# A change to a kernel

A Trainium2 kernel in raw Bass. Each change is traced through the code before it is run; then its result is given, and at the end why.

## The inputs

From the reference program:

~~~python
D_MODEL = 1024
BATCH = 1
SEQ = 256
DEPTH = 2
GRID_W = 64
CTX_LEN = 256
N_MIXERS = 4
EPS = 1e-6
ROPE_THETA = 10000.0
Q_BLOCK = 128
FNET_GROUPS = 8
FNET_GROUP_DIM = D_MODEL // FNET_GROUPS
DIFF_HEAD_DIM = 64
DIFF_HEADS = D_MODEL // (2 * DIFF_HEAD_DIM)
HGRN_EXPAND = 128
HGRN_HEADS = D_MODEL // HGRN_EXPAND
HGRN_HEAD_V = D_MODEL // HGRN_HEADS
HGRN_FORGET_DIM = HGRN_HEADS * HGRN_EXPAND
HGRN_CHUNK = 64
GQA_HEAD_DIM = 128
GQA_Q_HEADS = D_MODEL // GQA_HEAD_DIM
GQA_KV_HEADS = 2
GQA_GROUP = GQA_Q_HEADS // GQA_KV_HEADS
D_FF = -(-8 * D_MODEL // (3 * 256)) * 256
N_FNET_LAYERS = len(range(0, DEPTH, N_MIXERS))
N_DIFF_LAYERS = len(range(1, DEPTH, N_MIXERS))
N_HGRN_LAYERS = len(range(2, DEPTH, N_MIXERS))
N_GQA_LAYERS = len(range(3, DEPTH, N_MIXERS))
DEPTH_2 = 1
D_MIX = D_MODEL
D_LRU = D_MIX // 2
LRU_HEADS = 8
LRU_HEAD_DIM = D_LRU // LRU_HEADS
CONV_WIDTH = 4
LRU_C = 8.0
D_GLA = D_MIX - D_LRU
GLA_HEADS = 4
GLA_DV = D_GLA // GLA_HEADS
TOP_K = 2
def setup_inputs(seed=0):
    out = dict(first_inputs(seed))
    for name, value in second_inputs(seed + 1).items():
        if name != "x":
            out[name + "_2"] = value
    return out
def setup_inputs(seed=0):
    import zlib
    import numpy as np
    out = dict(_drawn_inputs(seed))
    spreads = {}
    factors = {'diff_q_gain': 3.458,
     'diff_k_gain': 4.78,
     'lru_br_2': 18.485,
     'lru_bi_2': 3.961,
     'gla_ba_2': 8.0,
     'b_coarse_2': 8.0,
     'b_fine_2': 8.0,
     'diff_subln_gain': 2.671}
    for name, (base, spread) in spreads.items():
        noise = np.random.default_rng([zlib.crc32(name.encode()), seed]).standard_normal(out[name].shape)
        drawn = base * np.exp(spread * noise) if base else spread * noise
        out[name] = __import__('jax').numpy.asarray(drawn.astype(out[name].dtype))
    for name, factor in factors.items():
        out[name] = (out[name] * factor).astype(out[name].dtype)
    return out
~~~

## The kernel

This version passes the check below. Parts that the changes do not touch are left out, as marked.

~~~python
import math
from contextlib import ExitStack
import numpy as np
import concourse.bass as bass
from concourse import mybir
F32 = mybir.dt.float32
F32R = mybir.dt.float32r
I32 = mybir.dt.int32
U32 = mybir.dt.uint32
ALU = mybir.AluOpType
ACT = mybir.ActivationFunctionType
AX = mybir.AxisListType.X
P = 128
D = 1024
KC = 8
L = 256
L2 = 512
# ... lines 18 to 21 left out
LAM_INIT = 0.8 - 0.6 * math.exp(-0.3 * 1)
# ... lines 23 to 56 left out
class Eng:
# ... lines 58 to 62 left out
    def wait(self, *toks):
        for t in toks:
# ... lines 65 to 72 left out
            self.q.append(lambda e, t=t: e.wait_ge(t.sem, t.val))
    def op(self, fn, deps, inc=True):
# ... lines 75 to 79 left out
        self.q.append(lambda e: fn(e).then_inc(self.sem, 1))
        return Tok(self.sem, self.n)
    def now(self):
        return Tok(self.sem, self.n) if self.n else None
# ... lines 84 to 86 left out
    def tt(self, out, a, b, op, *deps):
        return self.op(lambda e: e.tensor_tensor(out, a, b, op), deps)
    def ts(self, out, a, s1, op0, *deps):
        return self.op(lambda e: e.tensor_scalar(out, a, s1, None, op0), deps)
    def ts2(self, out, a, s1, op0, s2, op1, *deps):
        return self.op(lambda e: e.tensor_scalar(out, a, s1, s2, op0, op1), deps)
    def stt(self, out, a, s, op0, b, op1, *deps):
        return self.op(lambda e: e.scalar_tensor_tensor(out, a, s, b, op0, op1), deps)
# ... lines 95 to 102 left out
    def act(self, out, a, f, *deps, bias=0.0, scale=1.0, acc=None):
        if acc is not None:
            return self.op(lambda e: e.activation(out, a, f, bias=bias, scale=scale, accum_out=acc), deps)
        return self.op(lambda e: e.activation(out, a, f, bias=bias, scale=scale), deps)
    def mm(self, out, lhsT, rhs, start, stop, *deps, inc=False, skip=False):
        return self.op(lambda e: e.matmul(out, lhsT, rhs, start=start, stop=stop, skip_group_check=skip),
                       deps, inc)
    def tr(self, out, a, ident, *deps, inc=False):
        return self.op(lambda e: e.transpose(out, a, ident), deps, inc)
def program(nc, wblk, cols_d, cons_d, small_d, wa2_d, xin_d, dft_d, out_d):
    ctx = ExitStack()
    with ctx:
# ... lines 115 to 118 left out
        T = Eng(sem("s_pe"))
        V = Eng(sem("s_dve"))
        A = Eng(sem("s_act"))
        G = Eng(sem("s_pool"))
# ... lines 123 to 129 left out
        xT = sb("xT", [P, KC, L2])
        rst = sb("rst", [P, 2, L2])
        tmp = sb("tmp", [P, 4, L2])
# ... lines 133 to 140 left out
        def own(name, shape, dt=F32):
            g = nc.sbuf_tensor(name, shape, dt)
            held_mem.append(g)
            return g.__enter__()
        def give_back(keep=0):
            while len(held_mem) > keep:
                held_mem.pop().__exit__(None, None, None)
        whi = own("whi", [P, 2, BW], F32R)
        wlo = own("wlo", [P, 2, BW], F32R)
        hT = own("hT", [P, KC, L2])
        U = own("U", [P, 4, KC, 256])
        dft = own("dft", [P, 1280])
        yh = own("yh", [P, KC, L2], F32R)
        yl = own("yl", [P, KC, L2], F32R)
        def flatten(v):
            return v.rearrange("p a b c -> p (a b c)") if len(v.shape) == 4 else v.rearrange("p a b -> p (a b)")
        def squares(v):
            return flatten(v)[:, 0:KC * L2].rearrange("p (k n) -> p k n", k=KC)
        bank = [ctx.enter_context(nc.psum_tensor(f"bank{i}", [P, 512], F32)) for i in range(8)]
        free = [None] * 8
# ... lines 161 to 163 left out
        def take_bank():
            while avail[rr[0] % len(avail)] in held:
                rr[0] += 1
            i = avail[rr[0] % len(avail)]
            rr[0] += 1
            return i
# ... lines 170 to 176 left out
        def part(mem, off, *shape):
            n = int(np.prod(shape))
            v = mem[:, off:off + n]
            if len(shape) == 2:
                return v.rearrange("p (a b) -> p a b", a=shape[0])
            if len(shape) == 3:
                return v.rearrange("p (a b c) -> p a b c", a=shape[0], b=shape[1])
            return v
        s_in = {}
        def load(name, dst, src):
            s_in[name] = Tok(sem("s_in_" + name), 16)
            A.q.append(lambda e: e.dma_start(dst, src).then_inc(s_in[name].sem, 16))
# ... lines 189 to 191 left out
        load("dft", dft[:, :], dft_d)
# ... lines 193 to 195 left out
        t_eps = G.memset(eps, EPS)
        ident = con("ident")
        ones = con("ones")
# ... lines 199 to 202 left out
        def fetch(tag, used=BW):
            n = len(tags)
            tags.append(tag)
# ... lines 206 to 216 left out
            dst, src = ring_slots[slot][:, 0:used], wblk[n, :, 0:used]
            S.q.append(lambda e: e.dma_start(dst, src).then_inc(s_ring[slot], 16))
# ... lines 219 to 236 left out
        def split_begin():
            if plan and not going:
                tag, used = plan.pop(0)
                n = fetch(tag, used)
                going.append([tag, used, n, parts_n[0] % 2, 0, []])
                parts_n[0] += 1
        def split_piece():
# ... lines 244 to 247 left out
            r = slice(h * used // 4, (h + 1) * used // 4)
            w, hi, lo = ring_slots[slot][:, r], whi[:, j, r], wlo[:, j, r]
            t = A.act(hi, w, ACT.Copy, tok, parts_free[j])
            toks.append((G if h == 1 else V).tt(lo, w, hi.bitcast(F32), ALU.subtract, t, tok))
            going[0][4] += 1
            if h == 3:
                going.pop()
                released[n] = toks
                ahead.append((tag, j, whi[:, j, 0:used], wlo[:, j, 0:used], toks))
        def parts(tag, pieces=4):
# ... lines 258 to 261 left out
            got_tag, j, wh, wl, t = ahead.pop(0)
# ... lines 263 to 267 left out
        def mm3(out, w, x, start, stop, *deps, inc=False, swap=False, skip=False):
            T.wait(*deps)
            for n, (i, j) in enumerate(((0, 0), (0, 1), (1, 0))):
                a, b = (x[i], w[j]) if swap else (w[i], x[j])
                t = T.mm(out, a, b, start and n == 0, stop and n == 2, inc=inc and n == 2, skip=skip)
# ... lines 273 to 275 left out
        t_z = G.memset(cact[:, :, :, :], 0.0)
# ... lines 277 to 280 left out
        def ada_group(layer, cg):
            cond = cact[:, 1 if layer == 2 else 0, :, :]
            for kh in range(2):
                n, w = weights(("ada", layer, cg, kh))
                w = w.rearrange("p (k c) -> p k c", k=4)
                for g in range(4):
                    t = T.mm(bank[7][32 * g:32 * g + 32, :], cond[:, 4 * kh + g, :], w[:, g, :], kh == 0, kh == 1,
                             t_c0, t_c2, ada_rows_ok, inc=(g == 3))
                release(n, t)
            ada_flush()
            ta = A.act(arow[:, :], bank[7][:, :], ACT.Copy, t, T.now() if layer or cg else None)
            ada_rows_ok[:] = [ta]
            ada_turn.append((layer, cg, ta))
        def ada_flush():
            while ada_turn:
                layer, cg, ta = ada_turn.pop(0)
                b = take_bank()
                for j in range(4):
                    t = T.mm(bank[b][:, 2 * j:2 * j + 2], arow[:, j * P:(j + 1) * P], con("sel"), True, True, ta, free[b],
                             s_in["cons"], inc=(j == 3))
                pv = bank[b][:, 0:8].rearrange("p (c s) -> p s c", s=2)
                for s in range(1 if layer == 2 else 2):
                    o = s * 48 + cg * 4
                    free[b] = V.tt(mod[:, layer, o:o + 4], pv[:, s, :], col(f"ada{layer}", cg * 4, 4), ALU.add, t,
                                   s_in["cols"])
                    mod_tok[(layer, s, cg // 2)] = free[b]
        def modcol(layer, s, part, c):
            o = s * 48 + part * 8 + c
            return mod[:, layer, o:o + 1]
        acount = [0]
        def gain_cols(layer, s, part, gname, goff):
            o = acount[0]
            acount[0] += 8
            m = mod[:, layer, s * 48 + part * 8:s * 48 + part * 8 + 8]
            t = V.stt(amod[:, o:o + 8], m, 1.0, ALU.add, col(gname, goff, 8), ALU.mult, mod_tok[(layer, s, part)])
            return amod[:, o:o + 8], t
        def per_chunk(t_src, c):
            return t_src[c] if isinstance(t_src, dict) else t_src
        def sumsq(src, n, t_src, inv, sq, sq_free):
            guard = [V.now(), T.now()]
            b = take_bank()
            for c in range(KC):
                if c % 2:
                    ts = V.tt(sq[:, c, 0:n], src[:, c, :], src[:, c, :], ALU.mult, per_chunk(t_src, c), sq_free)
                else:
                    ts = A.act(sq[:, c, 0:n], src[:, c, :], ACT.Square, per_chunk(t_src, c), sq_free)
                t = T.mm(bank[b][:, 0:n], ones, sq[:, c, 0:n], c == 0, c == KC - 1, free[b], ts, s_in["cons"],
                         inc=(c == KC - 1))
            return rsqrt_of(bank[b][:, 0:n], rst[:, 0, 0:n], inv, t, b, guard)
        def rsqrt_of(src, dst, inv, t, b, guard=None):
            t1 = A.act(dst, src, ACT.Sqrt, t, t_eps, guard, bias=eps, scale=inv)
            free[b] = t1
# ... lines 333 to 352 stand in the diff
            return V.tt(lo, src, hi.bitcast(F32), ALU.subtract, t)
        def columns(tag, nblk, rhs, n, t_rhs, sink, first=0):
            for b in range(first, first + nblk):
                j, wh, wl, tw = parts((tag, b))
                ws = [w.rearrange("p (k c) -> p k c", k=KC) for w in (wh, wl)]
                i = None
                for m in range(2):
                    if n == L2 or m == 0:
                        i = take_bank()
                    o = 0 if n == L2 else m * n
                    for k in range(KC):
                        t = mm3(bank[i][:, o:o + n], [w[:, k, m * P:(m + 1) * P] for w in ws], [x[:, k, 0:n] for x in rhs],
                                k == 0, k == KC - 1, free[i], tw, per_chunk(t_rhs, k),
                                inc=(k == KC - 1 and (m == 1 or n == L2)))
                    if n == L2:
                        free[i] = sink(2 * b + m, bank[i][:, :], t)
                    elif m == 1:
                        free[i] = sink(b, bank[i][:, 0:2 * n].rearrange("p (m n) -> p m n", m=2), t)
                parts_free[j] = t
        def rows(tag, first, nblk, lhs, ntile, t_lhs, sink):
            for b in range(first, first + nblk):
                j, wh, wl, tw = parts((tag, b))
                ws = [w.rearrange("p (k c) -> p k c", k=KC) for w in (wh, wl)]
                for pr in range(ntile // 2):
                    i = take_bank()
                    for m in range(2):
                        tile = 2 * pr + m
                        for k in range(KC):
                            t = mm3(bank[i][:, m * 256:(m + 1) * 256], [w[:, k, :] for w in ws],
                                    [x[:, k, tile * P:(tile + 1) * P] for x in lhs], k == 0, k == KC - 1, free[i], tw,
                                    per_chunk(t_lhs, k), inc=(m == 1 and k == KC - 1), swap=True)
                    free[i] = sink(b - first, pr, bank[i][:, :].rearrange("p (m n) -> p m n", m=2), t)
                parts_free[j] = t
        def ffn(layer, n, H, t_h, hid, hsp, sil, t_mem, gate_cols, each):
            hid_tok = []
            sil_ok = {}
            for bp in range(FC // 2):
                ib = {}
                for what in range(2):
                    sl, wh, wl, tw = parts(("fin", layer, 2 * bp + what))
                    ws = [w.rearrange("p (k c) -> p k c", k=KC) for w in (wh, wl)]
                    for m in range(2):
                        i = ib[(what, m)] = take_bank()
                        for k in range(KC):
                            t = mm3(bank[i][:, 0:n], [w[:, k, m * P:(m + 1) * P] for w in ws], [x[:, k, 0:n] for x in H],
                                    k == 0, k == KC - 1, free[i], tw, per_chunk(t_h, k), inc=(k == KC - 1))
# ... lines 399 to 401 left out
                        else:
                            free[i] = V.tt(hid[:, 2 * bp + m, 0:n], sil[:, m, 0:n], bank[i][:, 0:n], ALU.mult, sil_ok[m], t, t_mem)
                            hid_tok.append(free[i])
                    parts_free[sl] = t
                each()
            done = {}
            nsp = 2 if n == L2 else 4
            hsp_free = [t_mem] * nsp
            nh = 4
            for half in range(2):
                ib = [take_bank() for _ in range(nh)]
                held.update(ib)
                hsp_tok = []
                def hid_pair(k):
                    hsp_tok.append(pair_of(hsp[:, k % nsp, 0, 0:n], hsp[:, k % nsp, 1, 0:n], hid[:, k, 0:n], hid_tok[k],
                                           hsp_free[k % nsp]))
                for kb in range(6):
# ... lines 419 to 421 left out
                    for kk in range(kn):
# ... lines 423 to 429 left out
                        for q in range(nh):
                            t = mm3(bank[ib[q]][:, 0:n], [w[:, kk, q * P:(q + 1) * P] for w in ws], hp, k == 0, k == FC - 1,
                                    free[ib[q]], tw, th_, inc=(k == FC - 1 or q == nh - 1))
                            if k == FC - 1:
                                c = half * 4 + q
                                tv = []
                                for s in range(n // L):
                                    tv.append(V.stt(xT[:, c, s * L:(s + 1) * L], bank[ib[q]][:, s * L:(s + 1) * L],
                                                    gate_cols(s, c), ALU.mult, xT[:, c, s * L:(s + 1) * L], ALU.add, t))
                                free[ib[q]] = tv
                                done[c] = tv
# ... lines 441 to 444 left out
            return done
        def everything():
            return [x for x in (T.now(), V.now(), A.now(), G.now()) if x]
        def ffn_phase(layer, n, streams, t_src, gate_cols, each):
            t_mem = everything()
            give_back(2)
            H = (own(f"Hh{layer}", [P, KC, n], F32R), own(f"Hl{layer}", [P, KC, n], F32R))
            hid = own(f"hid{layer}", [P, FC, n if n == L2 else L2])
            hsp = own(f"hsp{layer}", [P, 2 if n == L2 else 4, 2, n], F32R)
            sil = own(f"sil{layer}", [P, 2, n])
            th = norm(streams, n, t_src, squares(hid), t_mem, H, t_mem)
            return ffn(layer, n, H, th, hid, hsp, sil, t_mem + [V.now(), A.now(), T.now()], gate_cols, each)
        pending = [(1, b) for b in range(12)] + [(2, b) for b in range(12)]
        def ada_step(k=1):
            for _ in range(k):
                if pending:
                    ada_group(*pending.pop(0))
# ... lines 462 to 466 left out
        lat, cx, both = (0, L), (L, L2), (0, L2)
        th = norm([(lat, a0l, lambda c: modcol(0, 0, 0, c), t0l), (cx, a0c, lambda c: modcol(0, 1, 0, c), t0c)],
                  L2, s_in["x"], squares(U), None, hT, None)
# ... lines 470 to 472 left out
        t_sq = [V.now(), A.now(), T.now()]
        tu = {}
        cdsd = dft[:, 0:256]
        T.wait(s_in["dft"])
        for t4 in range(4):
            for g2 in range(4):
                i = take_bank()
                for m in range(2):
                    g = 2 * g2 + m
                    t = T.mm(bank[i][:, m * 256:(m + 1) * 256], hT[:, g, t4 * P:(t4 + 1) * P], cdsd, True, True,
                             free[i], th[g], inc=(m == 1))
                src = bank[i][:, :].rearrange("p (m n) -> p m n", m=2)
                dst = U[:, t4, 2 * g2:2 * g2 + 2, :]
                e = (t4 * 4 + g2) % 2
                tu[(t4, g2)] = free[i] = (A.act(dst, src, ACT.Copy, t, t_sq) if e else V.cp(dst, src, t, t_sq))
            ada_group(0, 6 + t4)
        cl = dft[:, 256:768].rearrange("p (t n) -> p t n", t=2)
        nsl = dft[:, 768:1280].rearrange("p (t n) -> p t n", t=2)
        ty = {}
        for g in range(KC):
            i = take_bank()
            for s in range(2):
                n4 = 0
                for t2 in range(2):
                    for r, f in ((0, cl), (1, nsl)):
                        t = T.mm(bank[i][:, s * L:(s + 1) * L], U[:, 2 * s + t2, g, r * P:(r + 1) * P], f[:, t2, :],
                                 n4 == 0, n4 == 3, free[i], tu[(2 * s + t2, g // 2)], inc=(s == 1 and n4 == 3))
                        n4 += 1
            free[i] = ty[g] = pair_of(yh[:, g, :], yl[:, g, :], bank[i][:, :], t)
            if g < 2:
                ada_group(0, 10 + g)
        ada_flush()
        tx = {}
        tmp_ok = {}
        def fnet_sink(c, ps, t):
            a = A.act(tmp[:, c % 4, :], ps, ACT.Identity, t, tmp_ok.get(c - 4), bias=col("fb", c))
            tx[c] = []
            for s in range(2):
                tx[c].append(V.stt(xT[:, c, s * L:(s + 1) * L], tmp[:, c % 4, s * L:(s + 1) * L], modcol(0, s, 2, c), ALU.mult,
                                   xT[:, c, s * L:(s + 1) * L], ALU.add, a, mod_tok[(0, s, 2)]))
            tmp_ok[c] = tx[c]
            return a
        columns("fnet", 4, (yh, yl), L2, ty, fnet_sink)
        a0l, t0l = gain_cols(0, 0, 4, "ng", 8)
        a0c, t0c = gain_cols(0, 1, 4, "ng", 8)
        tx = ffn_phase(0, L2, [(lat, a0l, lambda c: modcol(0, 0, 3, c), t0l), (cx, a0c, lambda c: modcol(0, 1, 3, c), t0c)],
                       tx, lambda s, c: modcol(0, s, 5, c), lambda: ada_step(1))
        ada_step(24)
        ada_flush()
        a1l, t1l = gain_cols(1, 0, 1, "ng", 16)
        a1c, t1c = gain_cols(1, 1, 1, "ng", 16)
        t_ffn = everything()
        give_back(2)
        H = (own("Hh", [P, KC, L2], F32R), own("Hl", [P, KC, L2], F32R))
        att = own("att", [P, 14336])
        th = norm([(lat, a1l, lambda c: modcol(1, 0, 0, c), t1l), (cx, a1c, lambda c: modcol(1, 1, 0, c), t1c)],
                  L2, tx, part(att, 0, KC, L2), t_ffn, H, t_ffn)
        t_ffn = t_ffn + everything()
        lr = sml("lamrow").rearrange("p (a b) -> p a b", a=4)
        tl = V.tt(tiny[:, 0:64], lr[:, 0, :], lr[:, 1, :], ALU.mult, s_in["small"])
        tl2 = V.tt(tiny[:, 64:128], lr[:, 2, :], lr[:, 3, :], ALU.mult, s_in["small"])
        tl = V.red(lcol[:, 0:2], tiny[:, 0:128].rearrange("p (a b) -> p a b", a=2), ALU.add, tl, tl2)
        tl = A.act(lcol[:, 2:4], lcol[:, 0:2], ACT.Exp, tl)
        tl = V.tt(lcol[:, 4:5], lcol[:, 3:4], lcol[:, 2:3], ALU.subtract, tl)
        t_nlam = V.ts(lcol[:, 5:6], lcol[:, 4:5], -LAM_INIT, ALU.add, tl)
        nlam = lcol[:, 5:6]
        t_sg = V.ts(lcol[:, 6:7], col("sg"), 1.0 - LAM_INIT, ALU.mult, s_in["cols"])
        sgc = lcol[:, 6:7]
        qT = part(att, 0, KC, L)
        kT = part(att, 2048, KC, L2)
        vt = part(att, 6144, 4, D)
        WT = part(att, 10240, 2, 4, L)
        sq = part(att, 10240, 4, L2)
        pbuf = part(att, 12288, 2, 2, L2)
        oT = tmp.rearrange("p a (b n) -> p (a b) n", b=2)
        bd64 = con("bd64")
        perm = con("perm")
        cosd = con("cos").rearrange("p (m n) -> p m n", m=2)
        sind = con("sin").rearrange("p (m n) -> p m n", m=2)
        q_ok, k_ok, v_ok = {}, {}, []
        pend = []
        def head_norm(view, gname, t, n):
            j = pend_n[0] % 2
            pend_n[0] += 1
            tq = G.tt(sq[:, j, :].rearrange("p (m n) -> p m n", m=n), view, view, ALU.mult, t, sq_ok[j])
            b = take_bank()
            tm = T.mm(bank[b][:, :], bd64, sq[:, j, :], True, True, free[b], tq, inc=True)
            sq_ok[j] = tm
            r = rst[:, j, :]
            t2 = rsqrt_of(bank[b][:, :], r, 1.0 / 64, tm, b, rst_ok[j])
            t3 = V.stt(view, view, col(gname), ALU.mult, r.rearrange("p (m n) -> p m n", m=n), ALU.mult, t2, t)
            rst_ok[j] = t3
            return t3
        def rope(view, t):
            b = take_bank()
            pv = bank[b][:, :].rearrange("p (m n) -> p m n", m=2)
            tm = T.mm(pv, perm, view, True, True, free[b], t, inc=True)
# ... lines 570 to 572 left out
            t1 = V.tt(sv, pv, sind, ALU.mult, tm, sq_ok[j])
            free[b] = t1
            t2 = G.tt(view, view, cosd, ALU.mult, tm)
            t3 = G.tt(view, view, sv, ALU.add, t1, t2)
# ... lines 577 to 583 left out
        def q_sink(b, ps, t):
            v = qT[:, 2 * b:2 * b + 2, :]
            ta = A.act(v, ps, ACT.Copy, t, t_ffn)
            later.append(("q", b, ta))
            flush(1)
            return ta
        def k_sink(c, ps, t):
            ta = A.act(kT[:, c, :], ps, ACT.Copy, t, t_ffn)
            later.append(("k", c, ta))
            flush(1)
            return ta
        def flush(keep):
            while len(later) > keep:
                what, i, ta = later.pop(0)
                if what == "q":
                    v = qT[:, 2 * i:2 * i + 2, :]
                    t = head_norm(v, "qg", ta, 2)
                    later2.append(("q", i, t))
                else:
                    v = kT[:, i, :].rearrange("p (m n) -> p m n", m=1)
                    t = head_norm(v, "kg", ta, 1)
                    k_ok[i] = t
                    if i % 2:
                        later2.append(("k", i, [t, k_ok[i - 1]]))
                while len(later2) > min(keep, 1):
                    rope_one()
        def rope_one():
            what, i, t = later2.pop(0)
            if what == "q":
                q_ok[2 * i] = q_ok[2 * i + 1] = rope(qT[:, 2 * i:2 * i + 2, :], t)
            else:
                t = rope(kT[:, i - 1:i + 1, 0:L], t)
                k_ok[i] = [k_ok[i], t]
                k_ok[i - 1] = [k_ok[i - 1], t]
        later2 = []
        columns("din", 4, H, L, th, q_sink)
        columns("din", 4, H, L2, th, lambda c, ps, t: k_sink(c - 8, ps, t), first=4)
        def v_sink(b, pr, ps, t):
            ta = A.act(vt[:, 2 * pr:2 * pr + 2, b * 256:(b + 1) * 256], ps, ACT.Copy, t, t_ffn)
            v_ok.append(ta)
            flush(0)
            return ta
# ... lines 626 to 638 stand in the diff
                pr = slice(64 * c, 64 * c + 64)
                tm = T.mm(bank[b][:, :], qT[pr, h, qt * P:(qt + 1) * P], kT[pr, h, :], True, True, free[b],
# ... lines 641 to 661 stand in the diff
            free[b] = t7
            w_tok[(h, qt)] = t7
        def values(h):
            b = take_bank()
            for k in range(4):
                tm = T.mm(bank[b][:, 0:L], vt[:, k, h * P:(h + 1) * P], WT[:, h % 2, k, :], k == 0, k == 3, free[b],
                          w_tok[(h, 0)], w_tok[(h, 1)], v_ok, inc=(k == 3))
            wt_ok[h % 2] = tm
# ... lines 670 to 700 stand in the diff
                for m in range(2):
                    c = 2 * b + m
                    tx[c] = V.stt(xT[:, c, 0:L], ps[:, m, :], modcol(layer, 0, chunk6, c), ALU.mult, xT[:, c, 0:L],
                                  ALU.add, t, mod_tok[(layer, 0, chunk6)])
                return tx[c]
            return f
        columns("dout", 4, H, L, od, add_sink(1, 2))
        a1l, t1l = gain_cols(1, 0, 4, "ng", 24)
        tx = ffn_phase(1, L, [(lat, a1l, lambda c: modcol(1, 0, 3, c), t1l)], tx, lambda s, c: modcol(1, s, 5, c), lambda: None)
        a2, t2a = gain_cols(2, 0, 1, "gmix", 0)
        t_ffn = everything()
        give_back(2)
        H = (own("Hh2", [P, KC, L], F32R), own("Hl2", [P, KC, L], F32R))
        M = (own("Mh", [P, KC, L], F32R), own("Ml", [P, KC, L], F32R))
        wls = own("wls", [P, 2, KC * 16], F32R)
        mx = own("mx", [P, 14608])
        th = norm([(lat, a2, lambda c: modcol(2, 0, 0, c), t2a)], L, tx, part(mx, 0, KC, L2), t_ffn, H, t_ffn)
        t_ffn = t_ffn + everything()
        lx = part(mx, 0, 4, 260)
        ly = part(mx, 1040, 4, L)
        gq = part(mx, 2064, 2, L)
        gk = part(mx, 2576, 2, L)
        gv = part(mx, 3088, 2, 512)
        gg = part(mx, 4112, 4, L)
        xc = part(mx, 5136, 4, L)
        lr_ = part(mx, 6160, 4, L)
        li_ = part(mx, 7184, 4, L)
        la = part(mx, 0, 4, L)
        w0 = part(mx, 8208, 4, L)
        w1 = part(mx, 9232, 4, L)
        glr = part(mx, 10256, L)
        sq = part(mx, 10512, KC, L2)
        mix = tmp.rearrange("p a (b n) -> p (a b) n", b=2)
        tz = G.memset(lx[:, :, 0:3], 0.0, t_ffn)
        got = {}
        def in_sink(b, ps, t):
            if b < 2:
                r = A.act(lx[:, 2 * b:2 * b + 2, 3:3 + L], ps, ACT.Copy, t, t_ffn)
            elif b < 4:
                r = A.act(ly[:, 2 * b - 4:2 * b - 2, :], ps, ACT.Gelu_apprx_tanh, t, t_ffn)
            elif b == 4:
                r = V.ts(gq[:, :, :], ps, 0.125, ALU.mult, t, t_ffn)
            elif b == 5:
# ... lines 744 to 749 left out
        def gv_sink(b, pr, ps, t):
            r = V.cp(gv[:, :, b * 256:(b + 1) * 256], ps, t, t_ffn)
            gv_tok.append(r)
            return r
        twl = pair_of(wls[:, 0, :], wls[:, 1, :], sml("wlr"), s_in["small"], t_ffn)
        wl2 = [wls[:, x, :].rearrange("p (k c) -> p k c", k=KC) for x in range(2)]
        b = take_bank()
        for k in range(KC):
            tm = mm3(bank[b][0:16, 0:L], [w[:, k, :] for w in wl2], [x[:, k, :] for x in H], k == 0, k == KC - 1, free[b],
                     th[k], twl, inc=(k == KC - 1))
        free[b] = tglr = V.cp(glr[0:16, :], bank[b][0:16, 0:L], tm, t_ffn)
        flat = lambda v: v.rearrange("p a b -> p (a b)")
        xs = {}
        def log1p_first(e, s, q, t):
            t = V.ts(s, e, 2.0, ALU.add, t)
            t = V.recip(s, s, t)
            t = V.tt(s, s, e, ALU.mult, t)
            return V.tt(q, s, s, ALU.mult, t)
        def log1p_last(out, s, q, t):
            t = V.ts(out, q, 2.0 / 13, ALU.mult, t)
            for d_ in (11, 9, 7, 5, 3):
                t = V.stt(out, out, 2.0 / d_, ALU.add, q, ALU.mult, t)
            return V.stt(out, out, 2.0, ALU.add, s, ALU.mult, t)
# ... lines 773 to 778 left out
        def gates_z():
            zb = take_bank()
            for m in range(2):
                tm = T.mm(bank[zb][:, m * L:(m + 1) * L], wa2[:, m * P:(m + 1) * P], glr[0:16, :], True, True, free[zb],
                          tglr, s_in["wa2"], inc=(m == 1))
            t = None
            for m in range(2):
                t = V.ts(gz[:, m * L:(m + 1) * L], bank[zb][:, m * L:(m + 1) * L], col("gba", m), ALU.add, tm, t_ffn)
            free[zb] = t
            t = V.ts(gs, gz, -1.0, ALU.mult, t)
            t = V.tt(gs, gs, gz, ALU.min, t)
            xs["e"] = A.act(ge, gs, ACT.Exp, t)
        def gates_first():
            xs["q"] = log1p_first(ge, gs, gw_, xs["e"])
        def gates_log():
            t = log1p_last(gt, gs, gw_, xs["q"])
            t = V.stt(gt, gz, 0.0, ALU.min, gt, ALU.subtract, t)
            xs["log"] = V.ts(gt, gt, 1.0 / 16, ALU.mult, t)
        def gates_sum():
            tb = []
            for m in range(8):
                o = gz[:, m * 64:(m + 1) * 64]
                i_ = gt[:, m * 64:(m + 1) * 64]
                tb.append(V.op(lambda e, o=o, i_=i_: e.tensor_tensor_scan(o, i_, i_, 0.0, ALU.add, ALU.bypass), (xs["log"],)))
            xs["e3"] = []
            for m in range(8):
                xs["e3"].append(A.act(ge[:, m * 64:(m + 1) * 64], gb[:, m * 64:(m + 1) * 64], ACT.Exp, tb,
                                      bias=gb[:, m * 64 + 63:m * 64 + 64], scale=-1.0))
            xs["e1"] = A.act(gs, gb, ACT.Exp, tb)
            xs["e2"] = A.act(gw_, gb, ACT.Exp, tb, scale=-1.0)
            xs["e4"] = A.act(dec, bl[:, :, 63], ACT.Exp, tb)
        def gates_qk():
            xs["ke"] = G.tt(ke, flat(gk), ge, ALU.mult, xs["e3"], got[5])
            xs["qd"] = V.tt(flat(gq), flat(gq), gs, ALU.mult, xs["e1"], got[4])
            xs["kd"] = V.tt(kd, flat(gk), gw_, ALU.mult, xs["e2"], got[5])
        def keys_turn():
            b = take_bank()
            for m in range(2):
                for t2 in range(2):
                    tm = T.tr(bank[b][:, (2 * m + t2) * P:(2 * m + t2 + 1) * P], ke[:, m * L + t2 * P:m * L + (t2 + 1) * P],
                              ident, free[b], xs["ke"], inc=(m == 1 and t2 == 1))
            free[b] = xs["ket"] = A.act(ket, bank[b][:, :], ACT.Copy, tm)
        def st(pr, m, n):
            return xT[pr, 2 * m + n // 2, L + (n % 2) * P:L + (n % 2 + 1) * P]
        st_tok = {}
        def states():
            for n in range(3):
                half = slice(64 * (n % 2), 64 * (n % 2) + 64)
                b = take_bank()
                for m in range(2):
                    o = (2 * m + n // 2) * P
                    tm = T.mm(bank[b][:, m * 256:(m + 1) * 256], ket[half, o:o + P], gv[half, n // 2, m * 256:(m + 1) * 256],
                              True, True, free[b], xs["ket"], gv_tok, inc=(m == 1))
                for m in range(2):
                    for hh in range(2):
                        pr = slice(64 * hh, 64 * hh + 64)
                        src = bank[b][pr, m * 256 + hh * P:m * 256 + (hh + 1) * P]
                        if n == 0:
                            r = V.cp(st(pr, m, 0), src, tm, t_ffn)
                        else:
                            r = V.stt(st(pr, m, n), st(pr, m, n - 1), dec[pr, m * 4 + n:m * 4 + n + 1], ALU.mult, src,
                                      ALU.add, tm, xs["e4"], st_tok[(n - 1, m, hh)])
                        st_tok[(n, m, hh)] = r
                free[b] = r
        sTb = [rst[:, 0, :], rst[:, 1, :]]
        tm0 = G.memset(rst[:, :, :], 0.0, t_ffn, *[th[k] for k in range(KC)])
# ... lines 845 to 847 left out
        def chunk_scores():
            for t2 in range(2):
                for h in range(4):
                    m, hh = h // 2, h % 2
                    pr = slice(64 * hh, 64 * hh + 64)
                    b = take_bank()
                    o = m * L + t2 * P
                    tm = T.mm(bank[b][:, 0:P], kd[pr, o:o + P], flat(gq)[pr, o:o + P], True, True, free[b], xs["kd"], xs["qd"],
                              inc=True)
                    dst, src = sTb[t2][:, h * P:(h + 1) * P], bank[b][:, 0:P]
                    free[b] = sc_tok[(h, t2)] = V.op(
                        lambda e, dst=dst, src=src: e.copy_predicated(dst, causal, src), (tm, tm0, s_in["cons"]))
        gm, g_sq = [], {}
        def heads(m):
            for hh in range(2):
                h = 2 * m + hh
                pr = slice(64 * hh, 64 * hh + 64)
                b = take_bank()
                for t2 in range(2):
                    T.mm(bank[b][:, t2 * P:(t2 + 1) * P], gv[:, t2, h * P:(h + 1) * P], sTb[t2][:, h * P:(h + 1) * P],
                         t2 == 0, False, free[b], sc_tok[(h, t2)], skip=True)
                for n in range(1, 4):
                    tm = T.mm(bank[b][:, n * 64:(n + 1) * 64], st(pr, m, n - 1),
                              flat(gq)[pr, m * L + n * 64:m * L + (n + 1) * 64], False, n == 3, st_tok[(n - 1, m, hh)],
                              skip=True, inc=(n == 3))
                free[b] = r = A.act(mix[:, 4 + h, :], bank[b][:, 0:L], ACT.Copy, tm, t_ffn)
                oh_tok.append(r)
            v2 = mix[:, 4 + 2 * m:6 + 2 * m, :]
            g_sq[m] = G.tt(sq[:, 1 + m, :].rearrange("p (a b) -> p a b", a=2), v2, v2, ALU.mult, oh_tok, xs["qd"], xs["kd"])
        def heads_norm(pr):
            v2 = mix[:, 4 + 2 * pr:6 + 2 * pr, :]
            b = take_bank()
            tm = T.mm(bank[b][:, :], ones, sq[:, 1 + pr, :], True, True, free[b], g_sq[pr], inc=True)
            r2 = sq[:, 3 + pr, :]
            t2_ = rsqrt_of(bank[b][:, :], r2, 1.0 / P, tm, b, xs["ke"])
            t3 = V.stt(v2, v2, col("gn"), ALU.mult, r2.rearrange("p (a b) -> p a b", a=2), ALU.mult, t2_)
            t3 = V.tt(v2, v2, gg[:, 2 * pr:2 * pr + 2, :], ALU.mult, t3, got[8 + pr])
            o2 = slice(4 + 2 * pr, 6 + 2 * pr)
            gm.append(pair_of(M[0][:, o2, :], M[1][:, o2, :], v2, t3, t_ffn))
        tcv = {}
        def conv(i):
            for c in (2 * i, 2 * i + 1):
                t = V.ts2(xc[:, c, :], lx[:, c, 0:L], col("cw", c), ALU.mult, col("cb", c), ALU.add, got[i], tz)
                for k in range(1, 4):
                    t = V.stt(xc[:, c, :], lx[:, c, k:k + L], col("cw", 4 * k + c), ALU.mult, xc[:, c, :], ALU.add, t)
                tcv[c] = t
        sp, se, s_, q_, o_ = (lcol[:, 24 + 4 * i:28 + 4 * i] for i in range(5))
        def decay_rate():
            lamc = col("lam", 0, 4)
            t = V.ts(sp, lamc, -1.0, ALU.mult)
            t2_ = V.tt(se, sp, lamc, ALU.min, t)
            t = A.act(se, se, ACT.Exp, t2_)
            t = log1p_last(o_, s_, q_, log1p_first(se, s_, q_, t))
            t = V.stt(o_, sp, 0.0, ALU.max, o_, ALU.add, t)
            xs["sp"] = V.ts(o_, o_, -8.0, ALU.mult, t)
        def lru_gates():
            for wname, bname, dst in (("wr", "br", lr_), ("wi", "bi", li_)):
                wv = sml(wname).rearrange("p (c n) -> p c n", c=4)
                for c2 in range(2):
                    b = take_bank()
                    for m in range(2):
                        c = 2 * c2 + m
                        tm = T.mm(bank[b][:, m * L:(m + 1) * L], wv[:, c, :], xc[:, c, :], True, True, free[b], tcv[c],
                                  s_in["small"], inc=(m == 1))
                    for m in range(2):
                        c = 2 * c2 + m
                        r = A.act(dst[:, c, :], bank[b][:, m * L:(m + 1) * L], ACT.Sigmoid, tm, t_ffn, bias=col(bname, c))
# ... lines 915 to 917 left out
        def lru_decay():
            for c in range(4):
                t = V.ts(la[:, c, :], lr_[:, c, :], o_[:, c:c + 1], ALU.mult, xs["wr"], xs["sp"], tcv[3], tcv[2], tcv[1], tcv[0])
            xs["th"] = A.act(fw0, fla, ACT.Tanh, t, t_ffn, scale=-1.0)
            xs["a2"] = A.act(fw1, fla, ACT.Exp, t, t_ffn, scale=2.0)
            xs["a"] = A.act(flr, fla, ACT.Exp, t)
            xs["gx"] = G.tt(fli, fli, fxc, ALU.mult, xs["wi"], tcv[3])
        def lru_input():
            t = V.stt(fw1, fw1, 1.0, ALU.add, fw0, ALU.mult, xs["th"], xs["a2"])
            t = V.ts(fw1, fw1, 1e-30, ALU.max, t)
            t = A.act(fw1, fw1, ACT.Sqrt, t)
            xs["u"] = V.tt(fw1, fw1, fli, ALU.mult, t, xs["gx"])
        mx_tok = {}
        def lru_scan():
            for c in range(4):
                a_, u_, o2 = lr_[:, c, :], w1[:, c, :], la[:, c, :]
                r = V.op(lambda e, a_=a_, u_=u_, o2=o2: e.tensor_tensor_scan(o2, a_, u_, 0.0, ALU.mult, ALU.add),
                         (xs["u"], xs["a"]))
                xs[("y", c)] = G.tt(mix[:, c, :], la[:, c, :], ly[:, c, :], ALU.mult, r, got[2], got[3], t_ffn)
        def lru_out():
            for c in range(4):
                mx_tok[c] = pair_of(M[0][:, c, :], M[1][:, c, :], mix[:, c, :], xs[("y", c)], t_ffn)
        def project(b):
            columns("win", 1, H, L, th, in_sink, first=b)
# ... lines 942 to 952 left out
        rows("win", 6, 1, H, 2, th, gv_sink)
# ... lines 954 to 969 left out
        for pr in range(2):
# ... lines 971 to 983 left out
        for t2 in range(2):
# ... lines 985 to 1005 left out
        for t2 in range(2):
            for q in range(2):
                bb = take_bank()
                for k in range(4):
                    t_tr = T.tr(bank[bb][:, k * P:(k + 1) * P], hT[:, 4 * q + k, t2 * P:(t2 + 1) * P], ident, free[bb], th,
                                inc=(k == 3))
                hi, lo = (x[:, t2, q * 512:(q + 1) * 512] for x in h2)
# ... lines 1013 to 1017 left out
        for t2 in range(2):
# ... lines 1019 to 1052 left out
        free[b] = comb_tok[-1]
# ... lines 1054 to 1059 left out
        tm = T.mm(bank[b][:, 64:96], ones, asg[:, 1, :], False, True, inc=True)
# ... lines 1061 to 1063 left out
        pv = bank[b][:, 0:64].rearrange("p (t e) -> p t e", t=2)
        t = V.stt(rk, pv, 1.0, ALU.add, asg, ALU.mult, tm)
        t_rk = V.ts(rkm, rk, -1.0, ALU.add, t)
        free[b] = t_rk
        acc = [0, 1, 2, 3]
        free[7] = ada_rows_ok
# ... lines 1070 to 1094 left out
        T, V, A = Eng(sem("s_pe_r")), Eng(sem("s_dve_r")), Eng(sem("s_act_r"))
# ... lines 1096 to 1109 left out
        def gather(q, c):
# ... lines 1111 to 1118 left out
            dst = xg[:, q % 2, c, :]
# ... lines 1120 to 1134 left out
        def gate_up(p):
# ... lines 1136 to 1144 left out
            t1 = fr[4] = A.act(sgb, bank[4][:, :], ACT.Silu, tg, h_tok.get(p - 1), t_prev)
# ... lines 1146 to 1164 left out
        def down(p):
            lhs = lambda k, i: hidT[:, p % 2, k, 64 * i:64 * i + 64]
            for half in range(2):
                t = side_by_side(bank[6 + half], p, "ed", half, 0, lhs, [fr[6 + half], t_tok[p]], True, True)
                dst = osb[:, p % 2, half * 512:(half + 1) * 512]
# ... lines 1170 to 1199 left out
        T.q.append(lambda e: e.wait_ge(routed[0].sem, routed[0].n).then_inc(s_done, 1))
        T, V, A = Eng(sem("s_pe_d")), Eng(sem("s_dve_d")), Eng(sem("s_act_d"))
# ... lines 1202 to 1209 left out
        for t2 in range(2):
# ... lines 1211 to 1229 left out
        def dense_up(p):
# ... lines 1231 to 1245 left out
            for i in range(2):
                for f in range(4):
                    dst = hide[:, p % 2, i, f, :]
# ... lines 1249 to 1273 left out
        T.q.append(lambda e: e.wait_ge(s_rel, 6 * NE).then_inc(s_done, 1))
# ... lines 1275 to 1278 left out
        T, V, A = (after(x) for x in mains)
        tails = (T, V, A)
        tm = Tok(s_done, 1)
        avail[:] = [4, 5]
        free[4] = free[5] = tm
# ... lines 1284 to 1290 left out
        S.q.append(lambda e: e.dma_start(out_d, hT[:, :, 0:L]).then_inc(s_out, 16))
        S.q.append(lambda e: e.wait_ge(s_out, 16))
# ... lines 1293 to 1318 left out
def constants():
    f = np.zeros((P, NCON), np.float32)
    dft = np.zeros((P, 1280), np.float32)
# ... lines 1322 to 1358 left out
def kernel(**inputs):
# ... lines 1360 to 1430 left out
    cons, dft = constants()
# ... lines 1432 to 1437 left out
~~~

## The check

Each version is built for the chip and then run in the instruction-level simulator with its race detector on. The run must end, and the outputs must be finite and agree with the reference within bounds. A version can fail by a data race, a semaphore race, a deadlock, NaN or inf, wrong values, a read of memory that it has not written, or a refusal by the build. The simulator fills memory that was never written with NaN and refuses most reads of bytes that still belong to an earlier tile.

## Change 1, to the kernel above

~~~diff
--- before.py
+++ after.py
@@ -333,20 +333,29 @@
             return V.recip(dst, dst, t1)
         def norm(streams, n, t_src, sq, sq_free, dst, dst_free):
             tr = sumsq(xT[:, :, 0:n], n, t_src, 1.0 / D, sq, sq_free)
-            done = {}
+            done = {c: [] for c in range(KC)}
+            pair = isinstance(dst, tuple)
+            def finish(c, ys):
+                for ((a, b_), acols, bcol, tk), y, t in ys:
+                    if bcol is not None and pair:
+                        hi, lo = dst[0][:, c, a:b_], dst[1][:, c, a:b_]
+                        t = V.stt(lo, y, bcol(c), ALU.add, hi.bitcast(F32), ALU.subtract, t)
+                    done[c].append(t)
+            prev = None
             for c in range(KC):
-                done[c] = []
-                for (a, b_), acols, bcol, tk in streams:
+                ys = []
+                for stream in streams:
+                    (a, b_), acols, bcol, tk = stream
                     y = dst[:, c, a:b_] if bcol is None else sq[:, c, a:b_]
                     t = V.stt(y, xT[:, c, a:b_], acols[:, c:c + 1], ALU.mult, rst[:, 0, a:b_], ALU.mult, tr, tk,
                               dst_free if bcol is None else None)
-                    if bcol is not None and isinstance(dst, tuple):
-                        hi, lo = dst[0][:, c, a:b_], dst[1][:, c, a:b_]
-                        t = A.act(hi, y, ACT.Identity, t, tk, dst_free, bias=bcol(c))
-                        t = V.stt(lo, y, bcol(c), ALU.add, hi.bitcast(F32), ALU.subtract, t)
-                    elif bcol is not None:
-                        t = A.act(dst[:, c, a:b_], y, ACT.Identity, t, tk, dst_free, bias=bcol(c))
-                    done[c].append(t)
+                    if bcol is not None:
+                        t = A.act((dst[0] if pair else dst)[:, c, a:b_], y, ACT.Identity, t, tk, dst_free, bias=bcol(c))
+                    ys.append((stream, y, t))
+                if prev:
+                    finish(*prev)
+                prev = (c, ys)
+            finish(*prev)
             return done
         def pair_of(hi, lo, src, *deps):
             t = A.act(hi, src, ACT.Copy, *deps)
@@ -626,13 +635,11 @@
         rows("din", 8, 4, H, 4, th, v_sink)
         flush(0)
         w_tok = {}
-        pb_ok = [None, None]
         wt_ok = [None, None]
-        wq_ok = [None, None]
         o_tok = []
         def scores(h, qt):
             res = []
-            j = (2 * h + qt) % 2
+            j = (2 * h + qt) % 3
             sc_ = tiny[:, 16 * j:16 * j + 16]
             for c in range(2):
                 b = take_bank()
@@ -641,21 +648,22 @@
                           q_ok[h], k_ok[h], inc=True)
                 t1 = V.red(sc_[:, c:c + 1], bank[b][:, :], ALU.max, tm, wq_ok[j])
                 t1 = V.ts(sc_[:, 2 + c:3 + c], sc_[:, c:c + 1], -0.125, ALU.mult, t1)
-                t2 = A.act(pbuf[:, j, c, :], bank[b][:, :], ACT.Exp, t1, pb_ok[j], bias=sc_[:, 2 + c:3 + c], scale=0.125,
+                t2 = A.act(pbufs[j][:, c, :], bank[b][:, :], ACT.Exp, t1, pb_ok[j], bias=sc_[:, 2 + c:3 + c], scale=0.125,
                            acc=sc_[:, 4 + c:5 + c])
                 free[b] = t2
                 res.append(t2)
             t3 = V.recip(sc_[:, 6:8], sc_[:, 4:6], res)
             t4 = V.tt(sc_[:, 8:9], sc_[:, 7:8], nlam, ALU.mult, t3, t_nlam)
-            t5 = V.ts(pbuf[:, j, 1, :], pbuf[:, j, 1, :], sc_[:, 8:9], ALU.mult, t4, res)
-            t6 = V.stt(pbuf[:, j, 0, :], pbuf[:, j, 0, :], sc_[:, 6:7], ALU.mult, pbuf[:, j, 1, :], ALU.add, t5)
+            p0, p1 = pbufs[j][:, 0, :], pbufs[j][:, 1, :]
+            t5 = V.ts(p1, p1, sc_[:, 8:9], ALU.mult, t4, res)
+            t6 = V.stt(p0, p0, sc_[:, 6:7], ALU.mult, p1, ALU.add, t5)
             wq_ok[j] = t6
             return t6
         def turn(h, qt, t6):
-            j = (2 * h + qt) % 2
+            j = (2 * h + qt) % 3
             b = take_bank()
             for k in range(4):
-                tm = T.tr(bank[b][:, k * P:(k + 1) * P], pbuf[:, j, 0, k * P:(k + 1) * P], ident, free[b], t6, inc=(k == 3))
+                tm = T.tr(bank[b][:, k * P:(k + 1) * P], pbufs[j][:, 0, k * P:(k + 1) * P], ident, free[b], t6, inc=(k == 3))
             pb_ok[j] = tm
             t7 = A.act(WT[:, h % 2, :, qt * P:(qt + 1) * P], bank[b][:, :].rearrange("p (k n) -> p k n", k=4), ACT.Copy,
                        tm, wt_ok[h % 2], hold)
@@ -670,31 +678,43 @@
             free[b] = A.act(oT[:, h, :], bank[b][:, 0:L], ACT.Copy, tm, t_ffn)
             o_tok.append(free[b])
         hold = everything()
-        pb_ok = [hold, hold]
-        wq_ok = [hold, hold]
+        pb_ok = [hold] * 3
+        wq_ok = [hold] * 3
+        pbufs = [pbuf[:, 0, :, :], pbuf[:, 1, :, :], rst[:, :, :]]
         jobs = [(h, qt) for h in range(KC) for qt in range(2)]
-        prev = None
+        od, o_sq = {}, {}
+        o_free = [hold]
+        squ, r = (dft[:, 512 * x:512 * x + 512].rearrange("p (m n) -> p m n", m=2) for x in range(2))
+        def square_heads(pr):
+            o2 = oT[:, 2 * pr:2 * pr + 2, :]
+            o_sq[pr] = G.tt(squ, o2, o2, ALU.mult, o_tok[2 * pr:2 * pr + 2], o_free[0])
+        def norm_heads(pr):
+            o2 = slice(2 * pr, 2 * pr + 2)
+            b = take_bank()
+            pv = bank[b][:, :].rearrange("p (m n) -> p m n", m=2)
+            tm = T.mm(pv, ones, squ, True, True, free[b], o_sq[pr], inc=True)
+            t2 = rsqrt_of(pv, r, 1.0 / P, tm, b, o_free[0])
+            t2 = V.stt(oT[:, o2, :], oT[:, o2, :], sgc, ALU.mult, r, ALU.mult, t2, t_sg)
+            o_free[0] = [tm, t2]
+            od[2 * pr] = od[2 * pr + 1] = pair_of(H[0][:, o2, 0:L], H[1][:, o2, 0:L], oT[:, o2, :], t2, hold)
+        late = []
+        def finish(job):
+            turn(*job)
+            if job[1] == 1:
+                values(job[0])
+                if late:
+                    norm_heads(late.pop(0))
+                if job[0] % 2:
+                    square_heads(job[0] // 2)
+                    late.append(job[0] // 2)
+        running = []
         for h, qt in jobs:
-            cur = (h, qt, scores(h, qt))
-            if prev:
-                turn(*prev)
-                if prev[1] == 1:
-                    values(prev[0])
-            prev = cur
-        turn(*prev)
-        values(prev[0])
-        od = {}
-        so = part(att, 0, 4, L2)
-        tq = G.tt(so.rearrange("p a (b n) -> p (a b) n", b=2), oT[:, :, :], oT[:, :, :], ALU.mult, o_tok, everything())
-        t_att = everything()
-        for pr in range(4):
-            b = take_bank()
-            tm = T.mm(bank[b][:, :], ones, so[:, pr, :], True, True, free[b], tq, inc=True)
-            t2 = rsqrt_of(bank[b][:, :], rst[:, pr % 2, :], 1.0 / P, tm, b, [V.now(), G.now()])
-            o2 = slice(2 * pr, 2 * pr + 2)
-            t2 = V.stt(oT[:, o2, :], oT[:, o2, :], sgc, ALU.mult, rst[:, pr % 2, :].rearrange("p (m n) -> p m n", m=2),
-                       ALU.mult, t2, t_sg)
-            od[2 * pr] = od[2 * pr + 1] = pair_of(H[0][:, o2, 0:L], H[1][:, o2, 0:L], oT[:, o2, :], t2, t_att)
+            running.append((h, qt, scores(h, qt)))
+            if len(running) > 2:
+                finish(running.pop(0))
+        for job in running:
+            finish(job)
+        norm_heads(late.pop(0))
         tx = {}
         def add_sink(layer, chunk6):
             def f(b, ps, t):
~~~

### Trace

1. The diff, hunk by hunk.
   - `norm`: the second V.stt (the `lo` part) of chunk c is issued after the first V.stt and A.act of chunk c+1. It touches `sq`, `dst` and `done`.
   - `scores`/`turn`: the slot goes from mod 2 to mod 3, and `pbuf[:, j, ...]` becomes `pbufs[j]`. `tiny` columns reach 48.
   - Setup: `pb_ok` and `wq_ok` get three entries, and `pbufs[2]` is `rst[:, :, :]`. The new `squ` and `r` are views of `dft[:, 0:512]` and `dft[:, 512:1024]`.
   - `square_heads`/`norm_heads` replace the final block that squared into `part(att, 0, 4, L2)` and normalized through `rst`.
   - The loop keeps two jobs running and interleaves the head norms.

2. `norm`: can `finish` use stale values? `ys` holds (stream, y, t) per chunk.
   - For c = 0, `prev` is None, so nothing runs. For c = 1, `finish(0, ys0)` issues `lo = y + b - hi` waiting on the A token of chunk 0. After c = 7, `finish(*prev)` completes chunk 7.
   - Each y is its own slice of `sq`, and nothing rewrites it in between.
   - With `bcol` None, or with one destination, the appended token is that of the last write. With a pair it is the token of `lo`, which waits for `hi`.
   - Closed: `done[c]` covers both writes.

3. Three slots: is slot j overwritten while in use?
   - Jobs 0, 1, 2 take slots 0, 1, 2. After scores of job 2, `len(running) > 2` finishes job 0, and `turn` sets `pb_ok[0] = tm`.
   - Job 3 then takes slot 0 and its Exp waits `pb_ok[0]`. Job 8 takes slot 2 after the turn of job 5. Job 15 takes slot 0 after the turn of job 12.
   - `sc_` is `tiny[:, 32:48]` for slot 2, inside the 128 columns used before. Its first reduction waits `wq_ok[j] = hold`.
   - Closed by the `pb_ok[j]` wait.

4. `rst` as a probability buffer: does `head_norm` still use it?
   - `hold = everything()` is taken after `flush(0)`, and the first Exp into slot 2 waits it.
   - The later `sumsq` in `ffn_phase` takes `guard = [V.now(), T.now()]`, which covers the transposes that read `rst` and the V writes.
   - Shape [P, 2, 512] matches `pbufs[j][:, c, :]` of 512. Closed.

5. Who owns `dft` at this point?
   - It is allocated by `dft = own("dft", [P, 1280])`, so it sits on `held_mem` after whi, wlo, hT and U. `ffn_phase(0, ...)` runs `give_back(2)`, which pops everything above whi and wlo, `dft` included.
   - The attention phase runs `give_back(2)` again, then owns Hh, Hl and `att`. No printed line allocates `dft` anew. The gaps between `att` and this use lie inside `rope` and just before `q_sink`.
   - So `squ` and `r` name memory that was handed back.

6. Which bytes are those, with stack-like release and reuse, counted from the end of wlo?
   - First layout: hT is 8·512·4 = 16384 bytes and U is 4·8·256·4 = 32768, so dft starts at 49152.
   - Attention layout: Hh and Hl are 16384 each, so att runs from 32768 to 90112. dft's start is att byte 16384, which is att element 4096.
   - `kT = part(att, 2048, KC, L2)` covers elements 2048 to 6143. Chunk 4 is 4096 to 4607 and chunk 5 is 4608 to 5119. Thus `squ` is exactly kT of head 4, and `r` is exactly kT of head 5.

7. Are those keys still needed when `squ` is first written?
   - Job index is 2h + qt. `square_heads(0)` is issued on finishing job 3, after scores of job 5. `norm_heads(0)` follows on finishing job 5, after scores of job 7.
   - Head 4's scores are jobs 8 and 9. They read `kT[pr, h, :]` with h = 4, after the overwrite. Head 5's are jobs 10 and 11, after Sqrt and reciprocal wrote `r`.
   - Both sets of keys are destroyed before use.

8. Is the overwrite also unordered, which would make it a race first?
   - The G write waits `o_tok[0:2]` and `hold`, so it follows every write of kT.
   - T waits `o_sq[0]` in `norm_heads(0)` before job 8's matmuls on the same queue, so the reads of head 4 follow the write.
   - For `r`, T waits in `values(3)` on `w_tok[(3, 1)]`, an A token. It lies behind the Exps of jobs 8 and 9, which wait V reductions issued after the reciprocal. Job 10's matmuls follow.
   - The next `squ` write waits `o_tok[3]`, behind head 4's matmuls on T. The Trainium skill's TensorE page states that matmuls start and complete in program order.
   - The next `r` write waits `tm`, which is issued on T after job 11's matmuls.
   - So no race arises on these bytes; the clobber happens every time.

9. What does job 8's read meet?
   - It goes through `att` but finds bytes last written through `dft`, an older allocation whose space was given back. The simulator refuses most reads of bytes that belong to an earlier tile, so the matmul of `scores(4, 0)` likely meets that refusal.
   - Without such a refusal the numbers would be finite but wrong: head 4 would score against squares of outputs and head 5 against reciprocal roots.

10. The remaining places.
   - `pv` is a three-dimensional PSUM view fed by `squ` of [P, 2, 256], 512 fp32 columns or one bank. The Trainium skill's PSUM page allows one bank per matmul.
   - G touches only SBUF in `square_heads`.
   - `late` holds pair 3 at the end, and the final `norm_heads` pops it. `od` gets all eight entries.
   - H is written only after `hold`, and its readers in the value projection are done by then. No circular wait appears.

11. Weighing. The fault certain on every schedule is the use of the given-back `dft` over live keys of heads 4 and 5. The ordering found in step 8 rules out a race as the first report. The forecast is a refused read of bytes left by another tile, with wrong values as the alternative if ownership is not noticed.

Verdict before the run: it reads memory that it has not written, or goes out of bounds (chance of passing: 4 in 100).

### Result

The version read memory that it had not written, or went out of bounds.

~~~text
RuntimeError: Attempt to read data for sbuf tensor att (id: 35) accessed memory that's potentially conflicting with
  - dft (line 144, 
~~~

## Trying a fix

Steps 5, 6 and 9 found this. The reader "att (id: 35)" is the attention layout's tile; "dft (line 144," cut off there, is the handed-back allocation behind `squ` and `r`. Scratch must come from live memory holding no needed data: `kT` of finished heads 0 and 1 fits.

~~~diff
--- before.py
+++ after.py
@@ -685,5 +685,5 @@
         od, o_sq = {}, {}
         o_free = [hold]
-        squ, r = (dft[:, 512 * x:512 * x + 512].rearrange("p (m n) -> p m n", m=2) for x in range(2))
+        squ, r = (kT[:, x, :].rearrange("p (m n) -> p m n", m=2) for x in range(2))
         def square_heads(pr):
             o2 = oT[:, 2 * pr:2 * pr + 2, :]
~~~

`squ` takes `kT` of head 0 and `r` that of head 1, 512 elements each, so the space total stays. The first write waits `o_tok[0:2]`, which follow `values(1)` on the tensor queue, behind jobs 0 to 3. `r` is written after the `squ` matmul, and later rounds wait `tm` and `t2`. Heads 2 to 7 stay intact. The remaining risk is a hidden fault in `norm` or in the third slot on `rst`. Chance of passing: 89 in 100.

The patched version passed the check.

The run confirms that `squ` and `r` no longer touch given-back bytes and that the outputs agree; the patched version was not run on a chip. The patch cures the fault, adds no wait, and gives up no part of the change: the three slots, the delayed `finish` and the interleaved head norms stay. No run tested those parts alone, so none is proven singly. The scratch is safe only while `squ` is first written after the scores of head 0, and `r` after those of head 1.

## Why change 1 failed

The rule is the check's: most reads of bytes that still belong to an earlier tile are refused. With the layout of step 6 and the code's order a chip would be harmed too, since live keys are overwritten before use (not run).

In the kernel before the change, the printed lines use `dft` only before its release, and the squares go to `part(att, 0, 4, L2)` after all scores.

The trace in hindsight. Steps 5 to 7 decided it, and their numbers and job order hold when recounted. Step 6 rested on an assumption, stack-like reuse; the message confirms that `att` and `dft` overlap, but not the exact offset or the reading instruction. The doubt in step 11, refusal or wrong values, is settled for the refusal. The patched version keeps the three slots, the delayed `finish` in `norm` and `rst` as third buffer, so the closings in steps 2 to 4 agree with its pass.

To carry over. When a change takes scratch from an existing buffer, check whether a `give_back` has already popped it, and compute which live tensor of the current phase now lies on those bytes.
